# A change to a kernel

A Trainium2 kernel in raw Bass. Each change is traced through the code before it is run; then its result is given, and at the end why.

## The inputs

From the reference program:

~~~python
D_MODEL = 1024
BATCH = 1
SEQ = 256
DEPTH = 1
HEAD_DIM = 64
BRANCH_WIDTH = D_MODEL // 2
N_BRANCH = 3
CONV_WIDTH = BRANCH_WIDTH
CONV_K = 3
FOX_HEADS = BRANCH_WIDTH // HEAD_DIM
SWA_HEADS = BRANCH_WIDTH // HEAD_DIM
SWA_KV_HEADS = 2
SWA_GROUP = SWA_HEADS // SWA_KV_HEADS
WINDOW = 128
BLOCK = 128
N_BUCKETS = 32
MAX_DISTANCE = WINDOW
MEM_LEN = 256
X_HEADS = 4
X_HEAD_DIM = D_MODEL // X_HEADS
_FF_RAW = -(-8 * D_MODEL // 3)
D_FF = -(-_FF_RAW // 256) * 256
IN_COLS = (3 * CONV_WIDTH + 3 * FOX_HEADS * HEAD_DIM + FOX_HEADS
           + (SWA_HEADS + 2 * SWA_KV_HEADS) * HEAD_DIM + N_BRANCH * D_MODEL)
RMS_EPS = 1e-6
NEG_INF = -1e30
HG_HEADS = 8
HG_KEY_DIM = 128
HG_VAL_DIM = D_MODEL // HG_HEADS
HG_KEY = HG_HEADS * HG_KEY_DIM
HG_VAL = HG_HEADS * HG_VAL_DIM
HG_CHUNK = 64
SG_GROUPS = 8
SG_GROUP_DIM = 64
SG_WIDTH = SG_GROUPS * SG_GROUP_DIM
SG_CHUNK = 128
FFN_HIDDEN = ((8 * D_MODEL // 3 + 255) // 256) * 256
PLE_DIM = 256
EPS = 1e-6
def setup_inputs(seed=0):
    out = dict(first_inputs(seed))
    for name, value in second_inputs(seed + 1).items():
        if name != "x":
            out[name + "_2"] = value
    return out
def setup_inputs(seed=0):
    import zlib
    import numpy as np
    out = dict(_drawn_inputs(seed))
    spreads = {}
    factors = {'sink': 7.578,
     'xattn_norm_g': 4.187,
     'mem_norm_g': 2.726,
     'hg_norm_2': 2.713,
     'sg_ln_g_2': 2.677,
     'sg_ln_b_2': 5.68}
    for name, (base, spread) in spreads.items():
        noise = np.random.default_rng([zlib.crc32(name.encode()), seed]).standard_normal(out[name].shape)
        drawn = base * np.exp(spread * noise) if base else spread * noise
        out[name] = jnp.asarray(drawn.astype(out[name].dtype))
    for name, factor in factors.items():
        out[name] = (out[name] * factor).astype(out[name].dtype)
    return out
~~~

## The kernel

This version passes the check below. Parts that the changes do not touch are left out, as marked.

~~~python
import numpy as np
import concourse.bass as bass
from concourse import mybir
F32 = mybir.dt.float32
F32R = mybir.dt.float32r
U8 = mybir.dt.uint8
ALU = mybir.AluOpType
ACT = mybir.ActivationFunctionType
X_AXIS = mybir.AxisListType.X
P = 128
T = 256
EPS = 1e-6
# ... lines 13 to 27 left out
def constants():
    i = np.arange(P)
    ident = np.eye(P, dtype=np.float32)
# ... lines 31 to 33 left out
    for h in LEVELS[:-2]:
        same = (i[:, None] // (2 * h)) == (i[None, :32] // (2 * h))
        other = (i[:, None] // h) != (i[None, :32] // h)
        masks.append(np.tile((same & other)[:32], (4, 1)).astype(np.float32))
# ... lines 38 to 49 left out
        self.sem, self.n, self.at = nc.alloc_semaphore(name), 0, {}
        self.counted = False
    def up(self, what):
        self.n += 1
        assert self.at.get(what, self.n) == self.n, what
        self.at[what] = self.n
        return self.sem, 1
    def on(self, what):
        return self.sem, self.at[what] if self.counted else 1
# ... lines 59 to 61 left out
    def then_inc(self, *_):
        return self
# ... lines 64 to 68 left out
def build(nc, d, out):
    def at(name, shape, dt, kb):
        return nc.alloc_sbuf_tensor_at(name, shape, dt, offset=BASE + int(kb * KB))
    def pair(name, nk, kb):
        two = at(name, [P, 2, nk, T], F32R, kb)
# ... lines 74 to 79 left out
    HA = pair("ha", 8, 72)
    GC = at("gc", [P, P], F32, 88)
    ident = at("ident", [P, P], F32, 88.5)
# ... lines 83 to 87 left out
    sc = at("sc", [P, 256], F32, 94.5)
    zero = sc[:, 0:1]
    epsc = sc[:, 1:2]
    eps4 = sc[:, 2:3]
# ... lines 92 to 101 left out
    fq = [at(f"fq{u}", [P, 4, T], F32, 164 + 4 * u) for u in range(2)]
    fk = [at(f"fk{u}", [P, 4, T], F32, 172 + 4 * u) for u in range(2)]
# ... lines 104 to 106 left out
    sq_ = [at(f"sq{u}", [P, 4, T], F32, 192 + 4 * u) for u in range(2)]
    sk = at("sk", [P, T], F32, 200)
    sv = [at(f"sv{u}", [P, 2, P], F32, 201 + u) for u in range(2)]
    cA = [at(f"ca{i}", [P, T], F32, 203 + i) for i in range(2)]
    cB = at("cb", [P, T], F32, 205)
    cumc = at("cumc", [P, T], F32, 206)
    skt = at("skt", [P, 2, P], F32, 96)
    z = at("z", [P, 4, T], F32, 96)
    cc = at("cc", [P, 4, T], F32, 100)
    YH = at("y_hi", [P, 12, T], F32R, 104)
    YL = at("y_lo", [P, 12, T], F32R, 116)
    bias = at("bias", [P, 8, 256], F32, 128)
    Lb = [at(f"lb{i}", [P, 384], F32, 136 + 1.5 * i) for i in range(3)]
    PT = [at(f"pt{i}", [P, 384], F32, kb) for i, kb in enumerate((140.5, 142, 203, 204.5))]
    small = at("small", [32, 768], F32, 120)
    bt = at("bt", [8, 384], F32, 124)
    mg = at("mg", [P, 2, 1024], F32, 184)
    mt = at("mt", [P, 2, 512], F32, 192)
    MG = (at("mg_hi", [P, 8, T], F32R, 128), at("mg_lo", [P, 8, T], F32R, 136))
    x_tm2 = at("x_tm2", [P, 2, 1024], F32, 196)
    nsq = at("nsq", [P, 8, T], F32, 164)
    nh = at("nh", [P, 8, T], F32, 174)
    xq = at("xq", [P, 8, T], F32, 184)
    xL = [at(f"xl{i}", [P, 2, T], F32, 192 + 2 * i) for i in range(2)]
    xPT = [at(f"xpt{i}", [P, 2, T], F32, 196 + 2 * i) for i in range(2)]
    OX = (at("ox_hi", [P, 8, T], F32R, 104), at("ox_lo", [P, 8, T], F32R, 112))
    PR = pair("pr", 22, 104)
# ... lines 134 to 138 left out
    kb = at("kb", [P, 4, T], F32, 120)
# ... lines 140 to 187 left out
    banks = [nc.alloc_psum_tensor(f"ps{i}", [P, 1024], F32) for i in range(4)]
    Sb = [banks[2][:, 0:512], banks[2][:, 512:1024]]
    Tb, Ob = banks[3][:, 0:512], banks[3][:, 512:1024]
    scratch = nc.dram_tensor("rel_rows", [8, 16, 384], F32)
    scr = scratch.ap()
    def split_sums(s):
        two = banks[s][:, :].rearrange("p (m u t) -> p m u t", u=2, t=T)
# ... lines 195 to 221 left out
    pe_turn, pe_sum, pe_score, pe_val = (signal(f"pe_{n}") for n in ("turn", "sum", "score", "value"))
    hi_done, a_split, a_evac, a_stat, a_soft, a_mix = (signal(f"act_{n}") for n in (
        "hi", "split", "evac", "stat", "soft", "mix"))
    p_pad = signal("pool_pad")
    lo_done, v_split, v_evac, v_stat, v_soft, v_mix = (signal(f"dve_{n}") for n in (
# ... lines 227 to 340 left out
    OWN = [slice(0, 64), slice(64, 128)]
    OTHER = [slice(64, 128), slice(0, 64)]
    KEY_ROWS = [slice(64, 68), slice(0, 4)]
    QUERY_ROWS = [slice(96, 100), slice(32, 36)]
    heads = [("fox", h) for h in range(8)] + [("swa", h) for h in (0, 4, 1, 5, 2, 6, 3, 7)]
    def sync(e):
# ... lines 347 to 360 left out
        e.dma_start(ident[:, :], d["c_big"][:, 0:128]).then_inc(s_id, 16)
# ... lines 362 to 377 left out
        for u in range(2):
            bias_u = d["forget_bias"].rearrange("a (m u) -> m u a", u=2)[:, u, :]
            e.dma_start(sc[KEY_ROWS[u], 16:17], bias_u, allow_slow_non_contiguous=True).then_inc(s_fb, 16)
            e.dma_start(sc[QUERY_ROWS[u], 16:17], bias_u, allow_slow_non_contiguous=True).then_inc(s_fb, 16)
# ... lines 382 to 399 left out
        e.wait_ge(*pe_val.on(("attn", 3)))
        e.wait_ge(*v_split.on(("y", 3)))
# ... lines 402 to 409 left out
        def gating_loads():
            e.wait_ge(*v_split.on(("ox", 3)))
# ... lines 412 to 431 left out
        e.wait_ge(*v_split.on(("ao", 1, 1)))
# ... lines 433 to 446 left out
    def tensor(e):
# ... lines 448 to 454 left out
        def unit(name, i, H, s, ready=None, free=None, K=8, nm=4, width=P, off=0):
# ... lines 456 to 466 left out
            for at_, (m, kk) in enumerate(tiles):
                k = k0 + kk
                if ready is not None and ready(k) != last_wait and m == 0:
                    last_wait = ready(k)
                    e.wait_ge(*last_wait)
                for j, (a, b) in enumerate(((wh, hi_x), (wh, lo_x), (wl, hi_x))):
                    mm = e.matmul(ps[0:width, m * T:(m + 1) * T], a[:, kk, m * width:(m + 1) * width], b[:, off + k, :],
                                  start=k == 0 and j == 0 and m % 2 == 0, stop=k == K - 1 and j == 2,
                                  skip_group_check=True)
# ... lines 476 to 479 left out
        def piece(name, H, s, ready=None, free=None, K=8, last=False, middle=None, direct=(), early=None):
            last_wait = None
            for n, k0, nk in U[name]:
# ... lines 483 to 489 left out
                for m, kk in tiles:
# ... lines 491 to 493 left out
                    if ready is not None and ready(k) != last_wait and m == 0:
# ... lines 495 to 503 left out
                    else:
                        e.matmul(banks[s][:, at_:at_ + 512], wh[:, kk, c], H[2][:, :, k, :], start=k == 0, stop=False,
                                 skip_group_check=True)
# ... lines 507 to 511 left out
        def unit_in_two(name, H, s, free):
# ... lines 513 to 516 left out
            for kk in range(nk):
                for m in range(4):
                    at_, c = banks[s][:, m * T:(m + 1) * T], slice(m * P, (m + 1) * P)
                    for j in range(2):
                        e.matmul(at_, wh[:, kk, c], H[j][:, kk, :], start=kk == 0 and j == 0 and m % 2 == 0, stop=False,
                                 skip_group_check=True)
# ... lines 523 to 533 left out
        def both(names, H, ss, ready=None, frees=(None, None), between=None, K=8, **kw):
# ... lines 535 to 539 left out
        def unit_tm(name, i, H, s, free=None, ncol=512, K=8, off=0):
# ... lines 541 to 545 left out
            for t in range(2):
                for kk in range(nk):
                    k = k0 + kk
                    for j, (a, b) in enumerate(((wh, H[0]), (wh, H[1]), (wl, H[0]))):
                        mm = e.matmul(banks[s][:, t * 512:t * 512 + ncol], b[:, off + k, t * P:(t + 1) * P],
                                      a[:, kk, 0:ncol], start=k == 0 and j == 0, stop=k == K - 1 and j == 2,
                                      skip_group_check=True)
            mm.then_inc(*unit_done.up(("unit", n)))
        def turn(name, src, s, g, free, ks=range(4)):
            if free is not None:
                e.wait_ge(*free)
            for k in ks:
# ... lines 558 to 560 left out
                if k % 2:
                    mm.then_inc(*pe_turn.up((name, g, k // 2)))
# ... lines 563 to 602 left out
        def sums_and_ple(name, s, i, ps, ready, ple_free):
            n, _, _ = U[f"ple{i}"][0]
            wh, wl = weights(n)
            def part(q):
                t_, c = q // 2, slice(T * (q % 2), T * (q % 2) + T)
                for k in range(2):
                    for j, (a, b) in enumerate(((wh, PL[0]), (wh, PL[1]), (wl, PL[0]))):
                        mm = e.matmul(banks[ps][:, q * T:(q + 1) * T], b[:, k, t_ * P:(t_ + 1) * P], a[:, k, c],
                                      start=k == 0 and j == 0 and q % 2 == 0, stop=k == 1 and j == 2,
                                      skip_group_check=True)
# ... lines 613 to 616 left out
            mm.then_inc(*pe_sum.up(("sums", name)))
# ... lines 618 to 630 left out
        e.transpose(banks[3][:, 512:528], g_tm[0:16, :], ident[0:16, 0:16]).then_inc(*pe_turn.up("gains a"))
# ... lines 632 to 638 left out
        e.wait_ge(*a_split.on("first block"))
        for j, (a, b) in enumerate(((wh, HA[0]), (wh, HA[1]), (wl, HA[0]))):
            if j == 1:
                e.wait_ge(*v_split.on(("x", 0)))
            elif j == 2:
                e.wait_ge(*lo_done.on(n))
            for k in range(2):
# ... lines 646 to 649 left out
                if j == 0:
                    e.wait_ge(*(a_split.on("first half") if k == 0 else hi_done.on(n)))
                for m in range(4):
                    mm = e.matmul(banks[0][:, m * T:(m + 1) * T], a[:, k, m * P:(m + 1) * P], b[:, k, :],
                                  start=k == 0 and j == 0 and m % 2 == 0, stop=False, skip_group_check=True)
# ... lines 655 to 657 left out
        unit("fq", 1, HA, 0, x_ready)
# ... lines 659 to 661 left out
        unit("fq", 2, HA, 0, x_ready)
        rows_of("x", 3, v_stat.on("bt"))
        unit("fq", 3, HA, 0, x_ready)
        e.wait_ge(s_g, 16 * 11)
        e.wait_ge(*v_stat.on("gains a"))
        e.transpose(banks[3][:, 512:512 + G_N], g_tm[0:G_N, :], ident[0:G_N, 0:G_N]).then_inc(*pe_turn.up("gains b"))
        unit_in_two("fk", HA, 1, v_split.on(("x", 1)))
        unit("fk", 1, HA, 1)
# ... lines 670 to 672 left out
        unit_tm("fv", 0, HA, 2, v_split.on(("x", 3)))
        unit_tm("fv", 1, HA, 2)
        e.wait_ge(s_m[1], 16)
        turn("mem", m_tm, 3, 1, v_split.on(("mem", 1)))
        for i, (n, k0, nk) in enumerate(U["svf"]):
            wh, wl = weights(n)
            if i == 0:
                e.wait_ge(*v_evac.on("fk"))
            arrived(n)
            for t_ in range(2):
                for kk in range(nk):
                    k = k0 + kk
                    for j, (a, b) in enumerate(((wh, HA[0]), (wh, HA[1]), (wl, HA[0]))):
# ... lines 686 to 725 stand in the diff
                e.wait_ge(*a_evac.on("sv"))
            if j >= 1:
                e.wait_ge(*v_split.on(("y", j - 1)))
            for t_ in range(2):
                q_, p_ = (slice(0, T), slice(0, T)) if t_ == 0 else (slice(P, T), slice(T, T + P))
                for n in range(4):
                    kind, h = heads[4 * j + n]
                    u = n % 2
                    val = fv[u][:, t_, h // 2, OWN[u]] if kind == "fox" else sv[u][:, t_, OWN[u]]
                    c0 = T * (n // 2)
                    mm = e.matmul(Ob[OWN[u], c0 + q_.start:c0 + q_.stop], val, PT[n][:, p_], start=t_ == 0 and n < 2,
# ... lines 737 to 748 stand in the diff
        for t_ in range(2):
            e.transpose(banks[3][:, 512 + t_ * P:512 + (t_ + 1) * P], skt[:, t_, :], ident[:, :])
# ... lines 751 to 757 stand in the diff
        for g in range(6):
            for i in range(2):
                unit_tm(f"gate{g}", i, HA, GATE_BANK[g], gate_free[g] if i == 0 else None)
                attention((6 if g == 0 else 8 + 2 * g) + i)
            if g == 0:
# ... lines 763 to 768 stand in the diff
        e.wait_ge(*v_split.on(("y", 3)))
        unit_tm("br02", 0, Y, 1, a_stat.on(("gate", 5)), K=4, off=8)
        e.wait_ge(s_x2, 16)
        turn("x2", x_tm2, 3, 0, a_soft.on(("pt", 15)))
        turn("x2", x_tm2, 2, 1, v_evac.on("br00"))
        unit_tm("br10", 0, Y, 0, v_evac.on("br01"), K=4)
        e.wait_ge(*v_stat.on(("merged", 0)))
# ... lines 776 to 782 left out
        both(("mo0", "mo1"), MG, (0, 1), lambda k: v_split.on(("mg", k // 4)),
             (v_evac.on("br10"), v_split.on(("mg", 0))), turn_merged)
        def h_ready(name):
            return lambda k: v_split.on((name, k // 2))
        def x_scores(h):
            S = Sb[h % 2]
            if h % 2 == 0:
                e.wait_ge(*v_evac.on(f"xq{h // 2}"))
            if h >= 2:
                e.wait_ge(*a_soft.on(("xexp", h - 2)))
            for t_ in range(2):
                for j in range(2):
                    mm = e.matmul(S[:, t_ * T:(t_ + 1) * T], xq[:, 2 * h + j, t_ * P:(t_ + 1) * P], xK[:, 2 * h + j, :],
                                  start=j == 0 and t_ == 0, stop=j == 1, skip_group_check=True)
            mm.then_inc(*pe_score.up(("cross", h)))
        def x_probs(h):
            e.wait_ge(*v_soft.on(("xp", h)))
            if h >= 1:
                e.wait_ge(*a_soft.on(("xpt", h - 1)))
            for kt in range(2):
                for t_ in range(2):
                    mm = e.transpose(Tb[:, kt * T + t_ * P:kt * T + t_ * P + P], xL[h % 2][:, t_, kt * P:(kt + 1) * P],
                                     ident[:, :])
            mm.then_inc(*pe_turn.up(("cross", h)))
        def x_values(h):
            O = x_out(h)
            e.wait_ge(*a_soft.on(("xpt", h)))
            e.wait_ge(*a_evac.on((f"mv{h // 2}", 1)))
            if h == 2:
                e.wait_ge(*v_split.on(("ox", 0)))
# ... lines 813 to 816 left out
            mm.then_inc(*pe_val.up(("cross", h)))
# ... lines 818 to 847 left out
        def ffn(b, ss, ready, free_of, sums_bank, sums_free, name):
            def norm_sums():
                column_sums(name, nsq, sums_bank, sums_free, v_stat.on(("fold", name)))
            for i in range(PIECES):
# ... lines 852 to 858 left out
                if b == "a" and i == 3:
# ... lines 860 to 863 left out
                    mm.then_inc(*pe_turn.up("ws"))
# ... lines 865 to 876 left out
        def mix_scores(i, n):
# ... lines 878 to 885 left out
            if h == 128:
                for w in range(2):
# ... lines 888 to 891 left out
                    mm.then_inc(*pe_score.up(("mix", i, n, w)))
# ... lines 893 to 905 left out
            mm.then_inc(*pe_score.up(("mix", i, n)))
        B_ = [banks[3][:, 0:512], banks[3][:, 512:1024]]
        def mix_values(i):
# ... lines 909 to 914 left out
            for j in range(2):
                for m in (2 * j, 2 * j + 1):
                    c0, vv = (m % 2) * T, [v[:, w, (4 * i + m) * P:(4 * i + m + 1) * P] for w in range(2)]
                    e.matmul(B_[j][:, c0:c0 + T], vv[0], Am[:, 2 * m, :], start=m % 2 == 0, stop=False,
                             skip_group_check=True)
                    e.matmul(B_[j][:, c0 + P:c0 + T], vv[1], Am[:, 2 * m + 1, 0:P], start=False, stop=True,
                             skip_group_check=True)
                    mm = e.matmul(B_[j][:, c0:c0 + P], vv[1], Am[:, 2 * m + 1, P:T], start=False, stop=True,
                                  skip_group_check=True)
                mm.then_inc(*pe_val.up(("mix", i, j)))
# ... lines 925 to 993 left out
        mm.then_inc(*pe_turn.up("p"))
# ... lines 995 to 1007 left out
        for i in range(4):
            free = (v_evac.on("bg9"), v_evac.on("bu9"), v_evac.on(("down", 0)), v_evac.on(("down", 1)))[i]
            piece(f"bd{i}", PR, (2, 0)[i % 2], (lambda k: v_split.on(("prod b", k // 2))) if i == 0 else None, free, K=22,
                  last=i == 3, direct=(1,) if i == 3 else (),
                  early=(lambda: first_sums("post ffn", 1, v_evac.on("bg10"))) if i == 3 else None)
        sums_and_ple("post ffn", 1, 1, 3, v_split.on("p"), v_evac.on("bu10"))
        def gate_unit(name, i, places, ready=None, free=None, by_place=False, last_free=None):
            n, k0, _ = U[name][i]
            wh, wl = weights(n)
            if free is not None:
                e.wait_ge(*free)
            arrived(n)
            def product(where, t_, a, b, kk):
                k = k0 + kk
                for j, (w, x) in enumerate(((wh, HA[0]), (wl, HA[0]), (wh, HA[1]))):
                    mm = e.matmul(where, x[:, k, t_ * P:(t_ + 1) * P], w[:, kk, a:b], start=k == 0 and j == 0,
                                  stop=k == 7 and j == 2, skip_group_check=True)
                return mm
            if not by_place:
                for kk in range(4):
                    if ready is not None:
# ... lines 1029 to 1031 left out
            else:
                for end, (where, t_, a, b) in enumerate(places):
                    if end == 2 and last_free is not None:
# ... lines 1035 to 1042 left out
        gate_unit("pg0", 0, pg0_at, x_ready_at("bd"), v_evac.on(("down", 2)))
        gate_unit("pg0", 1, pg0_at, x_ready_at("bd"))
        for i in range(2):
            e.wait_ge(*(a_stat.on(("ln", "post ffn")) if i == 0 else a_evac.on(("pp", 1))))
            for t_ in range(2):
                for k in range(4):
                    mm = e.transpose(banks[(1, 3)[i]][:, 512 * t_ + k * P:512 * t_ + (k + 1) * P],
                                     X[:, 4 * i + k, t_ * P:(t_ + 1) * P], ident[:, :])
# ... lines 1051 to 1056 stand in the diff
        h = LEVEL[n]
        if h == 128:
            return a_mix.on(("am", i, n, w))
        return a_mix.on(("am", i, n)) if h in (0, 64) else v_mix.on(("am", i, n))
    def blocks_of(ap, size):
        return ap[:, 0:8 * size].rearrange("p (m t) -> p m t", m=8)
    def scalar(e):
        def hi(n):
# ... lines 1065 to 1068 left out
            if n not in ring:
                e.wait_ge(*(v_stat.on(("merged2", 1, 1)) if n == U["ple0"][0][0] else v_split.on(("prod b", PIECES - 1))))
            elif ring.index(n) >= SPLIT:
                e.wait_ge(*unit_done.on(("unit", ring[ring.index(n) - SPLIT])))
            e.activation(h, r, ACT.Copy).then_inc(*hi_done.up(n))
        def hi_quarter(n, j):
            r, h, _ = slots(n)
            c = slice(512 * j, 512 * j + 512)
            if j == 0:
                e.wait_ge(*loaded[n])
                e.wait_ge(*unit_done.on(("unit", ring[ring.index(n) - SPLIT])))
            mm = e.activation(h[:, c], r[:, c], ACT.Copy)
# ... lines 1081 to 1088 left out
        def scaled_hi(name, H_, g, src2, gain):
            for k in range(2):
                mm = e.activation(H_[0][:, 2 * g + k, :], src2(k), ACT.Copy, scale=gain(2 * g + k))
            mm.then_inc(*a_split.up((name, g)))
        def norm_hi(name, H_, gname, s, g, js=(0, 1)):
            for j in js:
                e.wait_ge(*pe_turn.on((name, g, j)))
                scaled_hi(name, H_, 2 * g + j, lambda k: banks[s][:, (2 * j + k) * T:(2 * j + k + 1) * T],
                          lambda c: g_col(gname, c))
        def rs_tm(name, src, col):
            for t_ in range(2):
                e.activation(n_tm[:, t_, :], src[:, t_, :], ACT.Square,
                             accum_out=sc[:, col + t_:col + t_ + 1]).then_inc(*a_stat.up(("square", name, t_)))
# ... lines 1102 to 1107 left out
        def evac_tm(name, s, dst, col=None):
            e.wait_ge(*whole(name))
            for t_ in range(2):
                e.activation(dst(t_), banks[s][:, t_ * 512:t_ * 512 + 512], ACT.Copy,
                             scale=1.0 if col is None else sc[:, col + t_:col + t_ + 1]).then_inc(*a_evac.up((name, t_)))
# ... lines 1113 to 1133 left out
        e.wait_ge(*pe_turn.on(("x", 0, 0)))
        e.activation(HA[0][:, 0, :], banks[1][:, 0:T], ACT.Copy, scale=g_col("mix_norm_g", 0)).then_inc(
            *a_split.up("first block"))
        e.wait_ge(*loaded[0])
        e.activation(h[:, 0:512], r[:, 0:512], ACT.Copy).then_inc(*a_split.up("first half"))
        e.activation(HA[0][:, 1, :], banks[1][:, T:2 * T], ACT.Copy, scale=g_col("mix_norm_g", 1)).then_inc(
            *a_split.up(("x", 0)))
        e.activation(h[:, 512:1024], r[:, 512:1024], ACT.Copy).then_inc(*hi_done.up(0))
# ... lines 1142 to 1158 left out
        e.wait_ge(*p_pad.on("heads"))
        for t_ in range(2):
            v_t = banks[2][:, t_ * 512:t_ * 512 + 512].rearrange("p (m u c) -> p m u c", u=2, c=64)
            for u in range(2):
                mm = e.activation(fv[u][:, t_, :, OWN[u]], v_t[:, :, u, :], ACT.Copy, scale=sc[:, 22 + t_:23 + t_])
# ... lines 1164 to 1170 left out
        for t_ in range(2):
            r_t = sc[:, 22 + t_:23 + t_]
            e.activation(skt[:, t_, :], banks[1][:, 512 * t_ + P:512 * t_ + T], ACT.Copy, scale=r_t)
            for u in range(2):
                by_parity = banks[1][:, 512 * t_ + T:512 * t_ + T + 16].rearrange("p (w m u) -> p u w m", w=2, u=2)[:, u]
                e.activation(skf[:, t_, OTHER[u]].rearrange("p (w c) -> p w c", w=2)[:, :, 0:4], by_parity, ACT.Copy,
                             scale=r_t)
            for u in range(2):
                mm = e.activation(sv[u][:, t_, OWN[u]], banks[1][:, 512 * t_ + 64 * u:512 * t_ + 64 * u + 64], ACT.Copy,
# ... lines 1180 to 1188 left out
        def softmax(i):
            kind, h = heads[i]
            L, mx = Lb[i % 3], sc[:, 64 + 8 * (i % 3):72 + 8 * (i % 3)]
            e.wait_ge(*v_soft.on(("max", i)))
            if kind != "fox":
                e.activation(mx[:, 4:6], mx[:, 0:2], ACT.Exp, bias=sinkc[:, h:h + 1]).then_inc(*a_soft.up(("sink", i)))
            e.activation(L[:, 0:P], L[:, 0:P], ACT.Exp, bias=mx[:, 0:1], accum_out=mx[:, 2:3])
            e.activation(L[:, P:3 * P], L[:, P:3 * P], ACT.Exp, bias=mx[:, 1:2],
                         accum_out=mx[:, 3:4]).then_inc(*a_soft.up(("exp", i)))
        def gate(i):
            e.wait_ge(*whole(f"gate{i}"))
            e.wait_ge(*v_stat.on("half r"))
            if i == 0:
                e.wait_ge(*v_stat.on("masks"))
            for t_ in range(2):
                mm = e.activation(gates[:, i, t_, :], tokens(GATE_BANK[i])[:, t_, :], ACT.Tanh, bias=zero,
                                  scale=sc[:, 24 + t_:25 + t_])
            mm.then_inc(*a_stat.up(("gate", i)))
        def probs(i):
# ... lines 1208 to 1223 stand in the diff
        e.wait_ge(*v_stat.on("cumulated"))
        for u, a in ((1, 0), (0, 1)):
            r = QUERY_ROWS[u]
# ... lines 1227 to 1233 stand in the diff
                hi(u + 2)
                if name == "cb" and k == 0:
                    gate(0)
                attention(t)
                t += 1
        for i in range(1, 6):
            for k, (u, _, _) in enumerate(U[f"gate{i}"]):
# ... lines 1241 to 1243 left out
                if i == 2 and k == 0:
                    e.wait_ge(*v_stat.on("conv"))
                    e.activation(YH[:, 0:4, :], cc[:, :, :], ACT.Copy).then_inc(*a_split.up("conv"))
                attention(t)
                t += 1
        for g in range(2):
# ... lines 1250 to 1255 left out
            if g == 0:
                for j in range(2):
                    e.wait_ge(*pe_turn.on(("x2", j, 1)))
                    e.activation(X[:, 4 * j:4 * j + 4, :], banks[(3, 2)[j]][:, :], ACT.Copy).then_inc(*a_evac.up(("x2", j)))
            else:
                hi(U["mo0"][1][0])
            e.wait_ge(*pe_turn.on(("mg", g, 1)))
            e.activation(MG[0][:, 4 * g:4 * g + 4, :], wide(banks[(1, 3)[g]][:, :]), ACT.Copy, scale=0.5).then_inc(
# ... lines 1264 to 1279 left out
        def x_softmax(h):
            b = h % 2
            L, mx, S = xL[b], sc[:, 64 + 8 * b:72 + 8 * b], Sb[b]
            e.wait_ge(*v_soft.on(("xmax", h)))
# ... lines 1284 to 1286 left out
            mm.then_inc(*a_soft.up(("xexp", h)))
        def x_probs(h):
            e.wait_ge(*pe_turn.on(("cross", h)))
            if h >= 2:
                e.wait_ge(*pe_val.on(("cross", h - 2)))
            e.activation(xPT[h % 2][:, :, :], Tb, ACT.Copy).then_inc(*a_soft.up(("xpt", h)))
        def ox_hi(h):
            e.wait_ge(*pe_val.on(("cross", h)))
            e.activation(OX[0][:, 2 * h:2 * h + 2, :], wide(x_out(h)), ACT.Copy).then_inc(*a_split.up(("ox", h)))
# ... lines 1296 to 1320 left out
        def ple(i, s):
            e.wait_ge(*whole(f"ple{i}"))
            e.activation(pp[:, :, 512 * i:512 * i + 512], by_rows(s), ACT.Copy, scale=0.5).then_inc(*a_evac.up(("pp", i)))
        def ffn(b, name, ready, sums_bank, ss):
            def prod_hi(i):
                e.wait_ge(*v_stat.on((f"prod {b}", i)))
                e.activation(PR[0][:, 2 * i:2 * i + 2, :], prod[i % 4][:, :, :],
                             ACT.Copy).then_inc(*a_split.up((f"prod {b}", i)))
            for i in range(PIECES):
# ... lines 1330 to 1339 left out
                e.activation(silu[w][:, :, :], split_sums(ss[2 * (i % 2)])[1], ACT.Copy).then_inc(*a_evac.up(f"{b}g{i}"))
# ... lines 1341 to 1346 left out
                if i >= 4:
                    e.wait_ge(*v_split.on((f"prod {b}", i - 4)))
                e.activation(prod[w][:, :, :], split_sums(ss[2 * (i % 2) + 1])[1], ACT.Copy).then_inc(*a_evac.up(f"{b}u{i}"))
# ... lines 1350 to 1361 left out
        def mix_exps(i, n):
# ... lines 1363 to 1369 left out
            if h == 1:
                e.wait_ge(*v_mix.on(("in ready", i)))
                e.activation(klo, halves(kf[:, :, :], h)[0], ACT.Copy)
                e.activation(kup, halves(kb[:, :, :], h)[1], ACT.Copy).then_inc(*a_mix.up(("k1", i)))
            else:
                e.wait_ge(*v_mix.on(("xf", i, n - 1)))
                e.wait_ge(*pe_score.on(("mix", i, n - 2)))
# ... lines 1377 to 1384 left out
        def mix_scores(i, n):
            h = LEVEL[n]
            if h == 0:
                e.wait_ge(*pe_score.on(("mix", i, n)))
                if i == 1:
                    e.wait_ge(*v_mix.on(("own", 0)))
                e.activation(An[:, :, :], blocks_of(Sb[0], 32), ACT.Copy).then_inc(*a_mix.up(("am", i, n)))
            elif h == 64:
                e.wait_ge(*pe_score.on(("mix", i, n)))
                if i == 1:
                    e.wait_ge(*pe_val.on(("mix", 0, 1)))
# ... lines 1396 to 1398 left out
            elif h == 128:
                for w in range(2):
                    dst = Am[:, :, P:T].rearrange("p (m w) t -> p m w t", w=2)[:, :, w, :]
                    src = Sb[w].rearrange("p (m t) -> p m t", m=4)
                    e.wait_ge(*pe_score.on(("mix", i, n, w)))
                    e.activation(dst, src, ACT.Copy).then_inc(*a_mix.up(("am", i, n, w)))
        prs = [slice(0, 2), slice(2, 4)]
        B_ = [banks[3][:, 0:512], banks[3][:, 512:1024]]
        def mix_norm(i):
            for j in range(2):
                e.wait_ge(*pe_val.on(("mix", i, j)))
                e.activation(ho[:, prs[j], :], B_[j], ACT.Copy).then_inc(*a_mix.up(("ho", i, j)))
                e.wait_ge(*a_mix.on(("ho", i, j)))
                e.activation(hs[:, prs[j], :], ho[:, prs[j], :], ACT.Square).then_inc(*a_mix.up(("hs", i, j)))
        def mix_out(i):
# ... lines 1414 to 1419 left out
            for j in range(2):
                k0 = 4 * i + 2 * j
                e.wait_ge(*v_mix.on(("ho", i, j)))
                e.activation(AO[0][:, k0:k0 + 2, :], ho[:, prs[j], :], ACT.Copy, scale=0.5).then_inc(*a_split.up(("ao", i, j)))
# ... lines 1424 to 1450 left out
        def h2_hi(g):
            e.wait_ge(*whole("fb0") if g >= 2 else unit_done.on(("unit", U["fb0"][0][0])))
            e.wait_ge(*v_stat.on(("h2", g)))
            e.activation(HA[0][:, 2 * g:2 * g + 2, :], h2[:, 2 * g:2 * g + 2, :], ACT.Copy).then_inc(*a_split.up(("h2", g)))
# ... lines 1455 to 1532 left out
        e.activation(BO[0][:, :, :], bo[:, :, :], ACT.Copy).then_inc(*a_split.up("bo"))
# ... lines 1534 to 1537 left out
        for i in range(2):
            for k, (u, _, _) in enumerate(U[f"gb{i}"]):
                slot(u, 1, 1 + 2 * i + k)
            e.wait_ge(*(v_split.on("bo") if i == 0 else v_mix.on(("zg", 1))))
# ... lines 1542 to 1567 left out
        def evac_pieces(name, square_name, piece, ss, before, late, direct):
# ... lines 1569 to 1572 left out
            for g in range(3):
# ... lines 1574 to 1577 left out
                e.activation(mix[:, 2 * g:2 * g + 2, :], split_sums(ss[g])[1], ACT.Copy).then_inc(*a_evac.up((name, g)))
# ... lines 1579 to 1585 left out
            for m in range(2):
# ... lines 1587 to 1590 left out
                else:
                    e.activation(mix[:, 6 + m, :], split_sums(ss[3])[1][:, m, :], ACT.Copy).then_inc(
                        *a_evac.up((name, 3, m)))
                    square(6 + m, 1)
        def wo_before(g):
# ... lines 1596 to 1599 left out
            if g == 1:
                e.wait_ge(*pe_turn.on("p"))
                e.activation(PL[0][:, :, :], wide(banks[0][:, 0:512]), ACT.Copy).then_inc(*a_split.up("p"))
# ... lines 1603 to 1612 left out
        def add_normed(name, split_name, s, gain, next_unit, square_name=None):
            inverse_root(name, Rm[:, :], banks[s][:, 0:T], pe_sum.on(("sums", name)))
            for k in range(8):
                e.wait_ge(*v_stat.on((split_name, k)))
                e.activation(HA[0][:, k, :], X[:, k, :], ACT.Copy, scale=gain(k)).then_inc(*a_split.up((split_name, k)))
# ... lines 1618 to 1639 left out
    def vector(e):
# ... lines 1641 to 1650 left out
        def scaled_lo(name, H_, g, src2, gain):
# ... lines 1652 to 1655 left out
            mm.then_inc(*v_split.up((name, g)))
# ... lines 1657 to 1660 left out
        def split_lo(what, hi, lo_, src, scale=1.0):
            e.wait_ge(*a_split.on(what))
            if scale == 1.0:
                e.tensor_tensor(lo_, src, hi.bitcast(F32), ALU.subtract).then_inc(*v_split.up(what))
            else:
                e.scalar_tensor_tensor(out=lo_, in0=src, scalar=scale, in1=hi.bitcast(F32), op0=ALU.mult,
                                       op1=ALU.subtract).then_inc(*v_split.up(what))
# ... lines 1668 to 1702 left out
        e.wait_ge(*pe_turn.on("gains a"))
# ... lines 1704 to 1713 left out
        e.tensor_scalar(sc[:, 24:26], sc[:, 22:24], 0.5, None, ALU.mult).then_inc(*v_stat.up("half r"))
# ... lines 1715 to 1719 left out
        evac_heads("fq", 0, fq, 0.125)
        e.wait_ge(*pe_turn.on("gains b"))
# ... lines 1722 to 1725 left out
        lo_for("fk")
        norm_lo("mem", MN, "mem_norm_g", 3, 0)
        evac_heads("fk", 1, fk, 1.0)
# ... lines 1729 to 1741 left out
        e.wait_ge(*pe_turn.on("sk"))
        e.wait_ge(s_fb, 64)
        e.tensor_scalar(cA[0][:, :], banks[3][:, 768:1024], fb, None, ALU.add).then_inc(*v_stat.up("f logit"))
        e.tensor_copy(sk[:, :], banks[3][:, 512:768]).then_inc(*v_evac.up("sk"))
        e.wait_ge(*v_stat.on("f logit"))
        e.tensor_scalar(cB[:, :], cA[0][:, :], 0.0, None, ALU.min).then_inc(*v_stat.up("f min"))
        rows_of("mem", Rm, 3)
        e.wait_ge(*v_stat.on("f min"))
# ... lines 1750 to 1756 stand in the diff
            if w:
                m0, m1 = M3[:, 0:P], M3[:, P:3 * P]
                e.wait_ge(s_m3, 16)
            else:
                m0, m1 = bias[:, h, P:T], bias[:, h, 0:T]
                e.wait_ge(s_bias, 16 * 8)
                e.wait_ge(s_sink, 16)
            if i >= 3:
                e.wait_ge(*pe_turn.on(("attn", i - 3)))
            e.wait_ge(*pe_score.on(("attn", i)))
            e.tensor_tensor_reduce(L[:, 0:P], S[:, 0:P], m0, 1.0, -3e38, ALU.add, ALU.max, mx[:, 0:1])
            e.tensor_tensor_reduce(L[:, P:3 * P], S[:, P:3 * P], m1, 1.0, -3e38, ALU.add, ALU.max,
                                   mx[:, 1:2]).then_inc(*v_soft.up(("raw max", i)))
            e.wait_ge(*v_soft.on(("raw max", i)))
            if w:
                e.tensor_scalar(mx[:, 0:2], mx[:, 0:2], -1.0, None, ALU.mult).then_inc(*v_soft.up(("max", i)))
# ... lines 1773 to 1782 stand in the diff
            e.wait_ge(*v_soft.on(("inverse", i)))
            e.tensor_scalar(L[:, 0:P], L[:, 0:P], mx[:, 6:7], None, ALU.mult)
            e.tensor_scalar(L[:, P:3 * P], L[:, P:3 * P], mx[:, 7:8], None, ALU.mult).then_inc(*v_soft.up(("p", i)))
        def y_lo(j):
# ... lines 1787 to 1796 stand in the diff
                                   ALU.mult)
        e.wait_ge(*p_pad.on("heads"))
        e.wait_ge(*v_stat.on("cumulated"))
        key_sums(0, 0, 1)
        e.tensor_copy(fq[0][QUERY_ROWS[0], 0, :], cumc[QUERY_ROWS[0], :]).then_inc(*v_stat.up("first sums"))
        key_sums(1, 0, 4)
# ... lines 1803 to 1809 stand in the diff
        lo(U["cc"][0][0] + 2)
        attention(2, square_rows)
        lo(U["cc"][1][0] + 2)
        attention(3)
        e.wait_ge(*v_stat.on("r squared"))
        evac("cc", 1, cc[:, :, :], rr)
        lo(U["cu"][0][0] + 2)
        attention(4)
        lo(U["cu"][1][0] + 2)
        attention(5)
# ... lines 1820 to 1833 left out
        attention(6, lambda: taps(0))
        lo(U["gate0"][1][0] + 2)
        attention(7, lambda: taps(1))
# ... lines 1837 to 1839 left out
        attention(8, lambda: taps(2))
        lo(U["cb"][1][0] + 2)
        attention(9, lambda: taps(3))
# ... lines 1843 to 1849 left out
        for i in range(1, 6):
            for k, (u, _, _) in enumerate(U[f"gate{i}"]):
# ... lines 1852 to 1901 left out
        def x_max(h):
            mx = sc[:, 64 + 8 * (h % 2):72 + 8 * (h % 2)]
            e.wait_ge(*pe_score.on(("cross", h)))
            e.reduce_max(mx[:, 0:2], Sb[h % 2].rearrange("p (t n) -> p t n", t=2), X_AXIS).then_inc(
                *v_soft.up(("raw xmax", h)))
            e.wait_ge(*v_soft.on(("raw xmax", h)))
            e.tensor_scalar(mx[:, 0:2], mx[:, 0:2], -1.0, None, ALU.mult).then_inc(*v_soft.up(("xmax", h)))
        def x_scale(h):
            L, mx = xL[h % 2], sc[:, 64 + 8 * (h % 2):72 + 8 * (h % 2)]
            e.wait_ge(*a_soft.on(("xexp", h)))
            e.reciprocal(mx[:, 6:8], mx[:, 2:4]).then_inc(*v_soft.up(("xinverse", h)))
            e.wait_ge(*v_soft.on(("xinverse", h)))
            for t_ in range(2):
                mm = e.tensor_scalar(L[:, t_, :], L[:, t_, :], mx[:, 6 + t_:7 + t_], None, ALU.mult)
            mm.then_inc(*v_soft.up(("xp", h)))
# ... lines 1917 to 1941 left out
        def ffn(b, name, ss):
            def prod_lo(i):
                split_lo((f"prod {b}", i), PR[0][:, 2 * i:2 * i + 2, :], PR[1][:, 2 * i:2 * i + 2, :], prod[i % 4][:, :, :])
            for i in range(PIECES):
# ... lines 1946 to 1948 left out
                if b == "a" and i == 4:
                    e.wait_ge(*pe_turn.on("ws"))
# ... lines 1951 to 1985 left out
        for g in range(4):
# ... lines 1987 to 1993 left out
            e.tensor_tensor(x_, two, x_, ALU.add).then_inc(*v_stat.up(("ad", g)))
# ... lines 1995 to 1999 left out
        e.wait_ge(*pe_sum.on(("sums", "pre")))
# ... lines 2001 to 2014 left out
        def half_gate(i, j):
# ... lines 2016 to 2022 left out
            if i == 1:
                e.wait_ge(*pe_score.on(("mix", 0, 8, 1)))
# ... lines 2025 to 2039 left out
        def mix_exps(i, n):
            h, b = LEVEL[n], n % 2
            if h == 0:
                e.wait_ge(*v_mix.on(("in ready", i)))
                e.tensor_tensor(Kt[0][:, :, :], kf[:, :, :], kb[:, :, :], ALU.add).then_inc(*v_mix.up(("k0", i)))
# ... lines 2045 to 2064 left out
        def mix_scores(i, n):
            if LEVEL[n] == 32:
                e.wait_ge(*mix_taken(i, n - 1))
                if i == 1:
                    e.wait_ge(*pe_val.on(("mix", 0, 1)))
# ... lines 2070 to 2073 left out
                e.wait_ge(*pe_score.on(("mix", i, n)))
# ... lines 2075 to 2078 left out
            elif LEVEL[n] not in (0, 64, 128):
                e.wait_ge(*mix_taken(i, n - 1))
                e.wait_ge(*pe_score.on(("mix", i, n)))
                e.copy_predicated(An[:, :, :], masks[:, n - 1, :].unsqueeze(1).broadcast_to([P, 8, 32]),
                                  blocks_of(Sb[n % 2], 32)).then_inc(*v_mix.up(("am", i, n)))
# ... lines 2084 to 2271 left out
        def add_normed(name, split_name, gname, gain):
# ... lines 2273 to 2284 left out
            for k in range(8):
# ... lines 2286 to 2290 left out
                e.scalar_tensor_tensor(out=HA[1][:, k, :], in0=X[:, k, :], scalar=gain(k), in1=HA[0][:, k, :].bitcast(F32),
                                       op0=ALU.mult, op1=ALU.subtract).then_inc(*v_split.up((split_name, k)))
# ... lines 2293 to 2300 left out
        for i in range(2):
            c = slice(512 * i, 512 * i + 512)
            e.wait_ge(*pe_turn.on(("out", i)))
            e.wait_ge(*a_evac.on(("pp", i)))
            e.tensor_tensor(y_tm[:, :, c], by_rows((1, 3)[i]), pp[:, :, c], ALU.add).then_inc(*v_stat.up(("turned", i)))
# ... lines 2306 to 2311 left out
        for end, (t_, a, b) in enumerate(ENDS):
            c = slice(512 + a, 512 + b)
            e.wait_ge(*v_stat.on(("turned", 1)))
# ... lines 2315 to 2319 left out
                lo(U[f"{name}{i}"][k][0] + 2)
    def pool(e):
        e.wait_ge(s_id, 16)
        for u in range(2):
            r = OTHER[u]
            for what, dst, c in (("query", fq[u], KEY_ROWS[u].start), ("key", fk[u], QUERY_ROWS[u].start)):
                e.tensor_copy(dst[r, :, :], ident[r, c:c + 4].unsqueeze(2).broadcast_to([64, 4, T])).then_inc(
                    *p_pad.up((what, u)))
                e.wait_ge(*p_pad.on((what, u)))
        e.memset(skf[:, :, :], 0.0).then_inc(*p_pad.up("heads"))
        for u in range(2):
            e.wait_ge(*p_pad.on("heads" if u == 0 else ("local query", 0)))
            e.memset(sq_[u][OTHER[u], :, :], 0.0).then_inc(*p_pad.up(("local query", u)))
    for engine in (sync, tensor, scalar, vector, pool):
        engine(Count())
    for s in signals:
        s.restart()
    with nc.Block() as block:
        @block.sync
        def _(e):
            sync(e)
        @block.tensor
        def _(e):
# ... lines 2343 to 2357 left out
def kernel(**inputs):
# ... lines 2359 to 2362 left out
    for name in _INS:
        a = np.ascontiguousarray(inputs[name])
        arrays[f"in_{name}"] = a
        d[name] = nc.dram_tensor(f"in_{name}", a.shape, mybir.dt.from_np(a.dtype), kind="ExternalInput").ap()
    for name, a in constants().items():
        arrays[name] = a
        d[name] = nc.dram_tensor(name, a.shape, mybir.dt.from_np(a.dtype), kind="ExternalInput").ap()
    out = nc.dram_tensor("out_0", (1, 256, 1024), F32, kind="ExternalOutput").ap()
# ... lines 2371 to 2373 left out
~~~

## The check

Each version is built for the chip and then run in the instruction-level simulator with its race detector on. The run must end, and the outputs must be finite and agree with the reference within bounds. A version can fail by a data race, a semaphore race, a deadlock, NaN or inf, wrong values, a read of memory that it has not written, or a refusal by the build. The simulator fills memory that was never written with NaN and refuses most reads of bytes that still belong to an earlier tile. The race detector takes semaphore waits and drains, with what follows from them, as order. Queue order serves between TensorE's matmuls and transposes, except in the row-tile case below; on another engine it does not order a compute instruction's write after an earlier compute instruction's read, whatever the distance. It also counts as data races, when nothing orders them, two engines on one PSUM bank and 32-partition quadrant, reads included; two matmuls from different row tiles of one tiling mode into one bank and quadrant; and two Pool instructions in which different Q7 cores both read or both write the same 16 partitions, the cores being counted from each operand's start partition. A wait on an engine's compute instruction covers its earlier compute instructions. Most reads of SBUF or PSUM bytes last written under another tensor's name are refused, padding included.

## Change 1, to the kernel above

~~~diff
--- before.py
+++ after.py
@@ -686,40 +686,43 @@
                         mm = e.matmul(banks[1][:, 512 * t_:512 * t_ + 272], b[:, k, t_ * P:(t_ + 1) * P], a[:, kk, :],
                                       start=k == 0 and j == 0, stop=k == 7 and j == 2, skip_group_check=True)
             mm.then_inc(*unit_done.up(("unit", n)))
-        def scores(i):
-            kind, h = heads[i]
-            S = Sb[i % 2]
-            if kind == "fox":
-                qq, kk_ = fq[h % 2][:, h // 2, :], fk[h % 2][:, h // 2, :]
-            else:
-                qq, kk_ = sq_[h // 4][:, h % 4, :], sk[:, :]
-            if i == 0:
+        def scores(p):
+            if p == 0:
                 e.wait_ge(*p_pad.on("heads"))
                 e.wait_ge(*v_evac.on("fk"))
                 e.wait_ge(*a_evac.on(("fv", 1)))
-                e.wait_ge(*v_stat.on("first sums"))
-            if i == 1:
                 e.wait_ge(*v_stat.on("key sums"))
                 e.wait_ge(*a_stat.on("query sums"))
-            if i == 8:
-                e.wait_ge(*p_pad.on(("local query", 1)))
+            if p == 4:
                 e.wait_ge(*v_evac.on("sq"))
                 e.wait_ge(*v_evac.on("sk"))
-            if i >= 2:
-                e.wait_ge(*v_soft.on(("max", i - 2)))
-            e.matmul(S[:, 0:P], qq[:, 0:P], kk_[:, 0:P], start=True, stop=True, skip_group_check=True)
-            e.matmul(S[:, P:P + T], qq[:, P:T], kk_[:, 0:T], start=False, stop=True,
-                     skip_group_check=True).then_inc(*pe_score.up(("attn", i)))
-        def probs(i):
-            L = Lb[i % 3]
-            e.wait_ge(*v_soft.on(("p", i)))
-            if i == 0:
+            if p >= 1:
+                e.wait_ge(*v_soft.on(("max", 2 * p - 1)))
+            sides = []
+            for i in (2 * p, 2 * p + 1):
+                kind, h = heads[i]
+                if kind == "fox":
+                    sides.append((fq[h % 2][:, h // 2, :], fk[h % 2][:, h // 2, :]))
+                else:
+                    r = OWN[h // 4]
+                    sides.append((sq_[h // 4][r, h % 4, :], sk[r, :]))
+            for c, q_, n in ((0, slice(0, P), P), (P, slice(P, T), T)):
+                for u in range(2):
+                    qq, kk_ = sides[u]
+                    mm = e.matmul(Sb[u][:, c:c + n], qq[:, q_], kk_[:, 0:n], start=c == 0, stop=True,
+                                  skip_group_check=True)
+                    if c:
+                        mm.then_inc(*pe_score.up(("attn", 2 * p + u)))
+        def probs(p):
+            if p == 0:
                 e.wait_ge(*v_stat.on(("rows", "mem")))
-            if i >= 1:
-                e.wait_ge(*a_soft.on(("pt", i - 1)))
-            for j in range(3):
-                mm = e.transpose(Tb[:, j * P:(j + 1) * P], L[:, j * P:(j + 1) * P], ident[:, :])
-            mm.then_inc(*pe_turn.up(("attn", i)))
+            if p >= 1:
+                e.wait_ge(*a_soft.on(("pt", 2 * p - 1)))
+            for i in (2 * p, 2 * p + 1):
+                e.wait_ge(*v_soft.on(("p", i)))
+                for j in range(3):
+                    mm = e.transpose(turned(i)[j], Lb[i % 3][:, j * P:(j + 1) * P], ident[:, :])
+                mm.then_inc(*pe_turn.up(("attn", i)))
         def values(j):
             e.wait_ge(*a_soft.on(("pt", 4 * j + 3)))
             if j == 2:
@@ -737,12 +740,12 @@
                                   stop=t_ == 1, skip_group_check=True)
             mm.then_inc(*pe_val.up(("attn", j)))
         def attention(t):
-            if t >= 4 and t % 4 == 3:
-                values(t // 4 - 1)
-            if 3 <= t < 19:
-                probs(t - 3)
-            if 1 <= t < 17:
-                scores(t - 1)
+            if t in VALUES_AT:
+                values(VALUES_AT.index(t))
+            if t % 2 == 0 and 4 <= t <= 18:
+                probs(t // 2 - 2)
+            if t % 2 == 0 and 2 <= t <= 16:
+                scores(t // 2 - 1)
         unit_in_two("sq", HA, 0, v_evac.on("fq"))
         rows_of("mem", 3, v_split.on(("mem", 3)))
         e.wait_ge(*a_evac.on("sv"))
@@ -751,7 +754,6 @@
             mm = e.transpose(banks[3][:, 768 + t_ * P:768 + (t_ + 1) * P], skf[:, t_, :], ident[:, :])
         mm.then_inc(*pe_turn.up("sk"))
         unit("sq", 1, HA, 0)
-        attention(1)
         linear("cc", HA, 1, None, a_evac.on("sv"), lambda i: attention(2 + i))
         linear("cu", HA, 0, None, v_evac.on("sq"), lambda i: attention(4 + i))
         gate_free = (v_evac.on("cc"), a_stat.on(("gate", 0)), v_evac.on("cb"), *(a_stat.on(("gate", g)) for g in (1, 2, 3)))
@@ -763,6 +765,7 @@
                 linear("cb", HA, 0, None, v_evac.on("cu"), lambda i: attention(8 + i))
         Y = (YH, YL)
         e.wait_ge(*v_split.on("conv"))
+        e.wait_ge(*a_soft.on(("pt", 15)))
         unit_tm("br00", 0, Y, 2, v_soft.on(("max", 15)), K=4)
         e.wait_ge(*v_split.on(("y", 1)))
         unit_tm("br01", 0, Y, 0, a_stat.on(("gate", 4)), K=4, off=4)
@@ -1051,6 +1054,11 @@
             mm.then_inc(*pe_turn.up(("out", i)))
         gate_unit("pg1", 0, pg1_at, None, v_evac.on(("down", 3, 1)), True, a_stat.on(("tg", 0)))
         gate_unit("pg1", 1, pg1_at, by_place=True)
+    VALUES_AT = (8, 12, 16, 19)
+    def turned(i):
+        if i % 2 == 0:
+            return [Tb[:, j * P:(j + 1) * P] for j in range(3)]
+        return [Tb[:, 3 * P:4 * P], Sb[0][:, 3 * P:4 * P], Sb[1][:, 3 * P:4 * P]]
     def x_out(h):
         return Sb[h // 2] if h % 2 else Ob
     def mix_taken(i, n, w=None):
@@ -1208,16 +1216,24 @@
             e.wait_ge(*pe_turn.on(("attn", i)))
             if i >= 4:
                 e.wait_ge(*pe_val.on(("attn", i // 4 - 1)))
-            e.activation(PT[i % 4][:, :], Tb[:, 0:384], ACT.Copy).then_inc(*a_soft.up(("pt", i)))
+            if i % 2 == 0:
+                e.activation(PT[i % 4][:, :], Tb[:, 0:384], ACT.Copy).then_inc(*a_soft.up(("pt", i)))
+            else:
+                e.activation(PT[i % 4][:, 0:P], turned(i)[0], ACT.Copy)
+                two = banks[2][:, :].rearrange("p (u c) -> p u c", u=2)[:, :, 3 * P:4 * P]
+                e.activation(PT[i % 4][:, P:3 * P].rearrange("p (u c) -> p u c", u=2), two,
+                             ACT.Copy).then_inc(*a_soft.up(("pt", i)))
         def y_hi(j):
             e.wait_ge(*pe_val.on(("attn", j)))
             e.activation(YH[:, 4 + 2 * j:6 + 2 * j, :], wide(Ob), ACT.Copy).then_inc(*a_split.up(("y", j)))
         def attention(t):
-            if t >= 4 and t % 4 == 3:
-                y_hi(t // 4 - 1)
-            if 3 <= t < 19:
+            if t in VALUES_AT:
+                y_hi(VALUES_AT.index(t))
+            if t % 2 == 0 and 4 <= t <= 18:
+                probs(t - 4)
                 probs(t - 3)
-            if 1 <= t < 17:
+            if t % 2 == 0 and 2 <= t <= 16:
+                softmax(t - 2)
                 softmax(t - 1)
         hi(U["sq"][1][0] + 2)
         e.wait_ge(*p_pad.on("heads"))
@@ -1227,7 +1243,6 @@
             mm = e.activation(fq[u][r, a:4, :], cumc[r, :].unsqueeze(1).broadcast_to([4, 4 - a, T]), ACT.Copy)
         mm.then_inc(*a_stat.up("query sums"))
         tables("exp_and_others")
-        attention(1)
         t = 2
         for name in ("cc", "cu", "gate0", "cb"):
             for k, (u, _, _) in enumerate(U[name]):
@@ -1750,7 +1765,7 @@
         e.wait_ge(*a_stat.on("f log"))
         e.tensor_tensor_scan(cumc[:, :], cB[:, :], cA[1][:, :], 0.0, ALU.add, ALU.subtract).then_inc(
             *v_stat.up("cumulated"))
-        def softmax(i, meanwhile=None):
+        def row_max(i):
             kind, h = heads[i]
             w, b = kind == "fox", i % 2
             S, L, mx = Sb[b], Lb[i % 3], sc[:, 64 + 8 * (i % 3):72 + 8 * (i % 3)]
@@ -1773,10 +1788,10 @@
             else:
                 e.tensor_scalar(mx[:, 0:2], mx[:, 0:2], sinkc[:, h:h + 1], -1.0, ALU.max,
                                 ALU.mult).then_inc(*v_soft.up(("max", i)))
-            if meanwhile is not None:
-                meanwhile()
+        def normalize(i):
+            L, mx = Lb[i % 3], sc[:, 64 + 8 * (i % 3):72 + 8 * (i % 3)]
             e.wait_ge(*a_soft.on(("exp", i)))
-            if not w:
+            if heads[i][0] != "fox":
                 e.tensor_tensor(mx[:, 2:4], mx[:, 2:4], mx[:, 4:6], ALU.add).then_inc(*v_soft.up(("sum", i)))
                 e.wait_ge(*v_soft.on(("sum", i)))
             e.reciprocal(mx[:, 6:8], mx[:, 2:4]).then_inc(*v_soft.up(("inverse", i)))
@@ -1787,10 +1802,15 @@
             y = slice(4 + 2 * j, 6 + 2 * j)
             split_lo(("y", j), YH[:, y, :], YL[:, y, :], wide(Ob))
         def attention(t, meanwhile=None):
-            if 1 <= t < 17:
-                softmax(t - 1, meanwhile)
-            if t >= 7 and t % 4 == 3:
-                y_lo(t // 4 - 1)
+            pair = (t - 2, t - 1) if t % 2 == 0 and 2 <= t <= 16 else ()
+            for i in pair:
+                row_max(i)
+            if meanwhile is not None:
+                meanwhile()
+            for i in pair:
+                normalize(i)
+            if t in VALUES_AT:
+                y_lo(VALUES_AT.index(t))
         def key_sums(u, a, b):
             r = KEY_ROWS[u]
             return e.tensor_scalar(fk[u][r, a:b, :], cumc[r, :].unsqueeze(1).broadcast_to([4, b - a, T]), -1.0, None,
@@ -1803,7 +1823,6 @@
         key_sums(0, 1, 4).then_inc(*v_stat.up("key sums"))
         lo(U["sq"][1][0] + 2)
         evac_heads("sq", 0, sq_, 0.125)
-        attention(1)
         def square_rows():
             e.wait_ge(*pe_turn.on("sk"))
             e.tensor_tensor(rr[:, :], Rw[:, :], Rw[:, :], ALU.mult).then_inc(*v_stat.up("r squared"))
~~~

### Trace

1. The diff, hunk by hunk.
- PE `scores(i)` becomes `scores(p)`. It writes both halves of `banks[2]` (`Sb[0]`, `Sb[1]`), the local heads now use 64-row operands, and the waits on "first sums" and `("local query", 1)` go.
- PE `probs(p)` transposes two heads. The odd head's three blocks go to `Tb[:, 384:512]`, `Sb[0][:, 384:512]` and `Sb[1][:, 384:512]`.
- PE `attention` works on even t, with `VALUES_AT` for values. `attention(1)` goes.
- Before `br00` there is a new wait on `("pt", 15)`.
- `VALUES_AT` and `turned` are new names in `build`.
- ACT `probs` copies the odd head from `Tb` and from a two-bank view of `banks[2]`. Its `attention` is paired.
- DVE softmax is split into `row_max` and `normalize`, run in pairs.

2. New names. `VALUES_AT` and `turned` are bound in `build` after `def tensor`, but the engine functions are first called at `engine(Count())`, near the end of `build`. Both are bound by then. `two` has shape [128, 2, 128] and matches `PT[..][:, P:3 * P]` viewed as (u c). Legal.

3. Trips. PE calls `cc` 2,3; `cu` 4,5; gate0 6,7; `cb` 8,9; gates 1 to 5 run 10 to 19. Even t from 2 to 16 gives scores p = 0..7, even t from 4 to 18 gives probs p = 0..7, and values run at 8, 12, 16 and 19. ACT handles softmax of t-2 and t-1, and probs of t-4 and t-3: at t=4 heads 0,1, at t=18 heads 14,15. The counts agree.

4. Could the new order deadlock? At t=2, PE scores 0,1; DVE takes the maxima of 0,1; ACT exponentiates both; DVE normalizes both. At t=4, PE `probs(0)` needs `("p", 0)` and `("p", 1)`, both from t=2. DVE `row_max(3)` waits on turn 0, which `probs(0)` gives before `scores(1)`. At t=6, `row_max(5)` waits on turn 2, given by `probs(1)`. `values(0)` at t=8 waits on pt 3, copied by ACT at t=6, and ACT's t=8 starts with `y_hi(0)`, which needs only `values(0)`. `values(1)` at t=12 wants pt 7, made at t=10, and the split of y 0, made by DVE at t=8. `values(3)` at 19 wants pt 15, made at 18. No cycle appears.

5. Removed waits on PE. "first sums" is raised on DVE before "key sums", and the PE still waits on the latter at p=0, which covers it. `("local query", 1)` guarded the zero padding in `OTHER` rows. The new operands are `sq_[h // 4][r, ...]` and `sk[r, :]` with r = `OWN[h // 4]`, so the padding is not read. The evacuation wait on "sq" stays.

6. Row tiles of the local heads. Heads come in the order 0,4,1,5,..., so even i uses rows 0:64 into `Sb[0]` and odd i uses rows 64:128 into `Sb[1]`. Different row tiles land in different banks. Transposes use all 128 rows, which is another mode. No conflict of two row tiles of one mode is formed.

7. Accumulate bits. For each bank, c=0 has `start=True` on columns 0:128, then c=P with `start=False` writes columns 128:384. The start cleared the bank's bits, so the second product overwrites, as the Trainium skill's PSUM page states for bits left clear. The transposes into columns 384:512 come between complete groups. The values are right.

8. Do DVE reads of `Sb` clear before the odd transposes? `probs(0)` waits on `("p", 1)`, raised after `row_max(0)` and `row_max(1)` on DVE with their semaphores. That closes the DVE side against the new PE writes into both halves of `banks[2]`.

9. Is `Tb` free when head 1's transpose writes it? PE at t=4 runs the three transposes of head 0, with `mm.then_inc(*pe_turn.up(("attn", i)))`. ACT then runs `e.activation(PT[i % 4][:, :], Tb[:, 0:384], ACT.Copy)`. PE continues to i=1, where the only wait is `e.wait_ge(*v_soft.on(("p", i)))`. That is a DVE event from t=2 and depends on no copy by ACT of head 0. The first transpose writes `turned(1)[0]` = `Tb[:, 384:512]`, columns disjoint from 0:384 but the same 2 KiB bank and the same four quadrants. The former `if i >= 1: e.wait_ge(*a_soft.on(("pt", i - 1)))` was per head. Now only `("pt", 2 * p - 1)` is waited for, at the start of the pair. Nothing orders the ACT read of head 2p before the PE write of head 2p+1. The PSUM page of the Trainium skill says that two engines on one bank and quadrant collide even at disjoint columns. This is a finding.

10. Is the ACT read of `Sb[0]`/`Sb[1]` ordered before the next scores? ACT copies `two` for head 1 after turn 1. PE goes from `probs(0)` straight into `scores(1)`, whose wait is `v_soft.on(("max", 1))`, met at t=2. It writes `Sb[0][:, 0:128]` with no wait on `("pt", 1)`. That is the same bank as ACT's read at 384:512, a second unordered pair. DVE's `row_max(2)` waits on score 2 and then reads `Sb[0]`, again beside ACT's copy: a third pair.

11. Could an order come indirectly? `("p", 1)` follows `("exp", 1)` on ACT, but ACT's `probs(0)` is issued after `softmax(1)` on ACT, so that wait does not cover the copy. The order holds in no middle trip either: at t=10, `probs(3)` waits on pt 5 but not on pt 6 between the heads.

12. The remaining places. The new wait on `("pt", 15)` before `br00` protects `banks[2]` there. The bank list `GATE_BANK` is in lines left out, so its gates are not judged.

13. Weighing. The deadlock, legality, value and unwritten-read suspicions closed. Steps 9 and 10 leave unordered accesses on every schedule. The `Tb` pair is met first, at t=4, with the `banks[2]` pairs just behind it. The forecast is that the race detector reports a PSUM bank conflict between TensorE and ScalarE.

Verdict before the run: it fails with a data race (chance of passing: 3 in 100).

### Result

The version failed with a data race.

~~~text
PsumBankConflict: PSUM bank conflict (core 0): Activation READ(ps3) and the earlier PE WRITE(ps3) both use PSUM bank 6, partitions 0-31, and nothing orders them: the earlier instruction is PE instruction #591 and engine Activation is only synchronized with PE instructions through #590.
Prior Instruction I-1257 :  PE Matmult wait:S[dve_soft]>=8 out=[dt.float32@ps3_set+384:[[1024, 128], [1, 128]]] in=[dt.float32@ident_60_set:[[128, 128], [1, 128]], dt.float32@lb1_102_set:[[384, 128], [1, 128]]] start_tensor_calc=True stop_tensor_calc=True is_transpose=True tile_size=(128, 128) tile_position=(0, 0) 
Current Instruction I-8240 : ACT Activation wait:S[pe_turn]>=12 out=[dt.float32@pt0_104_set:[[384, 128], [1, 384]]] in=[dt.float32@ps3_set:[[1024, 128], [1, 384]], 0, 1, 0] func=ActivationFunctionType.Copy  update:S[act_soft]++1
~~~

## Trying a fix

Step 9 found it: the write to ps3+384 from lb1 is head 1's first transpose, PE #591; the read into pt0 knows PE only through #590. ACT must wait for the pair's second turn. Step 10's banks[2] pairs need scores to wait on ("pt", 2 * p - 1).

~~~diff
--- before.py
+++ after.py
@@ -699,4 +699,5 @@
             if p >= 1:
                 e.wait_ge(*v_soft.on(("max", 2 * p - 1)))
+                e.wait_ge(*a_soft.on(("pt", 2 * p - 1)))
             sides = []
             for i in (2 * p, 2 * p + 1):
@@ -1214,5 +1215,5 @@
             mm.then_inc(*a_stat.up(("gate", i)))
         def probs(i):
-            e.wait_ge(*pe_turn.on(("attn", i)))
+            e.wait_ge(*pe_turn.on(("attn", i | 1)))
             if i >= 4:
                 e.wait_ge(*pe_val.on(("attn", i // 4 - 1)))
~~~

ACT now copies only after all six transposes of a pair, and the next scores follow the odd head's copy, so DVE's next maxima follow it too. The new risk is deadlock, since PE now waits on ACT within one trip. The needed turns and values come earlier in PE's trip, at t = 8, 12 and 16 too. The left-out lines before ACT's trips likely need only finished units, so passing is likely. Chance of passing: 86 in 100.

The patched version failed with a data race.

~~~text
RaceCondition: Single-core race (core 0)
WRITE(x_tm2_114) without proper synchronization with prior op WRITE(sq1_87) which is Pool instruction #11, but this WRITE is only synchronized with Pool instructions through #9. The current op is SDMA packets on HWDGE queue of SP (qSPDynamicHW) engines 0,1,2,3,4,5,6,7,8,9,10,11,12,13,14,15 (#89 on engine 0).
Prior Instruction I-11311 :  PL Memset wait:S[pool_pad]>=6 out=[dt.float32@sq1_87_set:[[1024, 64], [1, 1024]]] mode=Const constant=0  update:S[pool_pad]++1
Current Instruction I-311 :  SP DMACopy wait:S[dve_split]>=13 out=[dt.float32@x_tm2_114_set:[[2048, 128], [1024, 2], [1, 1024]]] in=[dt.float32@in_x_set:[[1024, 128], [131072, 2], [1, 1024]]] queue=qSPDynamicHW mode=Copy oob_is_err=True cce_op=AluOpType.bypass single_packet=False ant_dge_precooked=True  update:S[ld_x_again]+=16
~~~

### A second try, on top of the first

The PSUM fault is gone, and a race that it hid shows. Pool #11 clears OTHER rows of sq1, at 196 to 200; the SP load of x_tm2, at 196 to 204, overwrites them. It is ordered with Pool only through #9. The DMA follows pe_val and v_split of ("y", 3), so it inherited its order from the old scores wait on ("local query", 1), which the change dropped because the scores no longer read the padding. Step 5 weighed that reading, not the reuse of the bytes. No printed wait now covers that memset, nor the sq0 memset under mt and xL. A repair that keeps both memsets must order both before reuse. Restoring the wait at p == 4 does so for every later reader of the score chain; the signal of u = 1 follows that of u = 0 on Pool.

~~~diff
--- before.py
+++ after.py
@@ -695,4 +695,5 @@
                 e.wait_ge(*a_stat.on("query sums"))
             if p == 4:
+                e.wait_ge(*p_pad.on(("local query", 1)))
                 e.wait_ge(*v_evac.on("sq"))
                 e.wait_ge(*v_evac.on("sk"))
~~~

The fourth value product follows the local scores, so the loads after pe_val ("attn", 3) again follow both Pool memsets. Pool waits only on s_id and its own signals, so the restored wait cannot close a cycle. The first try's waits met no deadlock up to this point. What remains is another order lost with the dropped waits or trips and hidden behind this one. The other removed wait, on "first sums", is covered by "key sums". Chance of passing: 88 in 100.

The patched version passed the check.

The run confirms both orders in the simulator; the patched version was not run on a chip. The patch cures both faults. It gives up the overlap of the even head's copy with the odd head's transposes, and takes back one dropped wait. The `banks[2]` wait was not tested alone. That ACT's left-out trip lines allow it was a guess; so was the position of the `x_tm2` load. Dropping the unread padding memsets might also serve.

## Why change 1 failed

The check and the PSUM page of the Trainium skill give the first rule: two engines on one bank and quadrant need an order, even at disjoint columns. The wait on `("pt", i - 1)` before every head but the first supplied it for `Tb`. The second rule: bytes reused under another name need an order after their last write, read or not. On a chip the page reports `PSUM_COLLISION` and wrong read data when such accesses overlap.

The trace in hindsight. The forecast was right, and step 9 decided it. Step 11 rightly excluded an indirect order through `("p", 1)`.

Step 5 falls short: it drops `("local query", 1)` because the padding is not read, and does not ask what is later loaded over those bytes. The race in the second message rests on that. Step 12 looks only at `br00` among the later places and leaves `GATE_BANK` unjudged.

Step 10's further pairs in `banks[2]` follow from the printed waits but are in neither message. The patched version orders them with a wait that no run tested alone.

To carry over. When per-item PSUM work is batched into pairs, check for each removed per-item wait whether an access for one item can meet another engine's access for another item in the same bank and quadrant, disjoint columns included, with nothing that orders the two. A wait whose data is no longer read may still order a write before its bytes are reused.
